# A change to a kernel

A Trainium2 kernel in Tile. Each change is traced through the code before it is run; then its result is given, and at the end why.

## The inputs

From the reference program:

~~~python
D_MODEL = 1024
BATCH = 1
SEQ = 512
DEPTH = 2
GRID_W = 64
CTX_LEN = 256
A_HEADS = 4
A_HD = 64
A_WIDTH = A_HEADS * 2 * A_HD
B_HEADS = 8
B_HD = 64
B_WIDTH = B_HEADS * B_HD
B_DECAY_RANK = 64
B_ICL_RANK = 64
B_GATE_RANK = 128
C_WIDTH = 512
N_BRANCH = 3
IN_SIZES = (A_WIDTH, A_WIDTH, A_WIDTH,
            B_WIDTH, B_WIDTH, B_WIDTH,
            B_DECAY_RANK, B_ICL_RANK, B_GATE_RANK,
            C_WIDTH, C_WIDTH, C_WIDTH,
            N_BRANCH * D_MODEL)
N_IN = 3 * A_WIDTH + 3 * B_WIDTH + B_DECAY_RANK + B_ICL_RANK + B_GATE_RANK + 3 * C_WIDTH + N_BRANCH * D_MODEL
N_EXPERTS = 16
EXPERT_FF = 1024
CAPACITY_FACTOR = 2
ROPE_THETA = 10000.0
Q_BLOCK = 128
NORM_EPS = 1e-6
GN_EPS = 64e-5
kernel_name = "hybrid_diffusion_trunk"
~~~

The reference program's inputs, by name, type and shape:

~~~text
x: float32 [1, 512, 1024]
c: float32 [1, 1024]
ctx: float32 [1, 256, 1024]
c_ctx: float32 [1024]
norm1_g: float32 [2, 1024]
norm2_g: float32 [2, 1024]
ada_w: float32 [2, 1024, 6144]
ada_b: float32 [2, 6144]
w_in: float32 [2, 1024, 7936]
q_norm_g: float32 [2, 64]
k_norm_g: float32 [2, 64]
diff_lambda: float32 [2, 4, 64]
diff_subln_g: float32 [2, 128]
rwkv_conv_w: float32 [2, 3, 1536]
rwkv_w0: float32 [2, 2, 512]
rwkv_w_up: float32 [2, 2, 64, 512]
rwkv_a0: float32 [2, 2, 512]
rwkv_a_up: float32 [2, 2, 64, 512]
rwkv_g_up: float32 [2, 128, 512]
rwkv_k_k: float32 [2, 512]
rwkv_k_a: float32 [2, 512]
rwkv_r_k: float32 [2, 8, 64]
rwkv_ln_g: float32 [2, 512]
rwkv_ln_b: float32 [2, 512]
conv_w: float32 [2, 3, 512]
w_branch: float32 [2, 3, 512, 1024]
w_out: float32 [2, 1024, 1024]
router_w: float32 [2, 1024, 16]
exp_w1: float32 [2, 16, 1024, 1024]
exp_w3: float32 [2, 16, 1024, 1024]
exp_w2: float32 [2, 16, 1024, 1024]
~~~

## The kernel

This version passes the check below. Parts that the changes do not touch are left out, as marked.

~~~python
import math
from contextlib import ExitStack
import concourse.bass as bass
import concourse.tile as tile
from concourse import mybir
from concourse.masks import make_identity
F32 = mybir.dt.float32
F32R = mybir.dt.float32r
F16 = mybir.dt.float16
BF16 = mybir.dt.bfloat16
I32 = mybir.dt.int32
AF = mybir.ActivationFunctionType
# ... lines 13 to 16 left out
P = 128
D = 1024
KT = 8
SEQ = 512
CTX = 256
N = CTX + SEQ
NB = N // P
DEPTH = 2
NE = 16
CL = SEQ // 8
CC = CTX // 8
HD = 64
CH = 64
NCH = N // CH
# ... lines 31 to 35 left out
C_Q, C_K, C_V = 0, 512, 1024
# ... lines 37 to 51 left out
class Trunk:
# ... lines 53 to 61 left out
    def mm(self, out, lhsT, rhs, start, stop):
        return self.leg(self.nc.tensor.matmul(out, lhsT, rhs, start=start, stop=stop))
# ... lines 64 to 94 left out
    def load_w(self, src, row0, nk, col0, ncol, pool=None):
        nc, pool = self.nc, pool or self.wp
        raw = self.wp.tile([P, nk, ncol], F32, name="w_raw", tag="w_raw", bufs=self.w_bufs + 1)
# ... lines 98 to 100 left out
        hi = pool.tile([P, nk, ncol], F32R, name="w_hi", tag="w_hi", bufs=self.w_bufs)
        nc.scalar.activation(hi, raw, AF.Copy)
        lo = pool.tile([P, nk, ncol], F32R, name="w_lo", tag="w_lo", bufs=self.w_bufs)
        self.lo_eng.tensor_tensor(lo, raw, hi.bitcast(F32), ALU.subtract)
        return hi, lo
    def unit(self, col, full, use, end=None, hp=None):
        tc, hp = self.tc, self.fill_hp if hp is None else hp
        with tc.high_priority(hp):
            hi, lo = self.load_w(self.i["w_in"][self.l], 0, KT, col, P)
        yield 0.0
        pairs = ((hi, self.hhi), (hi, self.hlo), (lo, self.hhi))
        for a, n in ((CTX, SEQ), (0, CTX))[:2 if full else 1]:
            ps = self.psmm.tile([P, 512], F32, name="pw", tag=self.fl_tag, bufs=self.mm_bufs[self.fl_tag])
            for k in range(KT):
# ... lines 115 to 117 left out
                if k == KT - 1:
                    with tc.high_priority(hp):
                        use(a, n, ps[:, :n])
                yield 3 * n / 2400
        if end:
            with tc.high_priority(hp):
                end()
    def piece(self, l, g, k, t):
        nc, i, tc = self.nc, self.i, self.tc
        ws = []
        with tc.high_priority(self.fill_hp):
            if k == 0:
                t["row"] = self.ada_rows(l, g, self.rp)
            for h in range(2):
                w = self.wp.tile([P, 2, 512], F32, name="ada_w", tag="w_raw", bufs=self.w_bufs + 1)
                c0 = g * 2048 + h * 1024
                nc.sync.dma_start(w.rearrange("p a n -> p (a n)"), i["ada_w"][l, k * P:(k + 1) * P, c0:c0 + 1024])
                ws.append(w)
        yield 0.0
# ... lines 137 to 144 left out
        yield 0.9
# ... lines 146 to 183 left out
    def consts(self, ctx):
        nc, tc = self.nc, self.tc
        cp = self.cp = ctx.enter_context(tc.tile_pool(reuse_waits="tile", name="const", bufs=1))
# ... lines 187 to 199 left out
    def masks(self, mk):
# ... lines 201 to 208 left out
        same, a, b = (mk.tile([P, P], F32, name=n) for n in ("mk_s", "mk_a", "mk_b"))
# ... lines 210 to 221 left out
        for h in range(2):
            hs = slice(64 * h, 64 * h + 64)
            v.tensor_copy(self.scc[hs], self.scm[hs, :, :, hs])
        for l in range(6):
            blk(a, l + 1)
            blk(b, l)
            v.tensor_tensor(a, a, b, ALU.subtract)
# ... lines 229 to 232 left out
    def layer_params(self, l, pp, ps, tag):
# ... lines 234 to 247 left out
        pt = ps.tile([P, P], F32, name="prm_t", tag=tag)
# ... lines 249 to 255 left out
        a["c1"], a["c0"], a["c02"] = d[:, 16:20], d[:, 20:24], d[:, 24:28]
        v.tensor_copy(a["c1"], cols[:, R_KA:R_KA + 4])
        v.tensor_scalar(a["c0"], cols[:, R_KA:R_KA + 4], -1.0, 1.0, ALU.mult, ALU.add)
# ... lines 259 to 263 left out
        sc = a["msc"] = cp.tile([P, 2, 2, KT], F32, name="scl", tag="scl")
        a["s1"], a["s2"], a["sh1"], a["sh2"] = sc[:, 0], sc[:, 1], mc[:, 0], mc[:, 2]
# ... lines 266 to 288 left out
    def ada_rows(self, l, g, pool):
# ... lines 290 to 292 left out
        for j in range(4):
            c0 = g * 2048 + j * 512
            for w in range(2):
                nc.sync.dma_start(row[32 * j + w:32 * j + w + 1], self.i["ada_b"][l:l + 1, c0:c0 + 512])
        return row
    def ada(self, l, g, pool, ps, tag):
# ... lines 299 to 301 left out
        for k in range(KT):
            for h in range(2):
                w = pool.tile([P, 2, 512], F32, name="ada_w", tag="ada_w", bufs=8)
                c0 = g * 2048 + h * 1024
                nc.sync.dma_start(w.rearrange("p a n -> p (a n)"), i["ada_w"][l, k * P:(k + 1) * P, c0:c0 + 1024])
# ... lines 307 to 311 left out
    def ada_load(self, l, g, pool, tag, bufs=1):
# ... lines 313 to 316 left out
        pt = ps.tile([P, 4, P], F32, name="pac", tag=tag)
# ... lines 318 to 323 left out
    def row_bcast(self, dst, rows, c, w, ps, tag):
        for j in range(2):
# ... lines 326 to 328 left out
            self.nc.scalar.activation(dst[:, j * 512:(j + 1) * 512], pb, AF.Copy)
# ... lines 330 to 341 left out
    def norm_T(self, npool, ps, xs, seg):
# ... lines 343 to 345 left out
        for k in range(KT):
# ... lines 347 to 350 left out
            sc, sh = self.s1[:, s, k:k + 1], self.sh1[:, s, k:k + 1]
# ... lines 352 to 354 left out
            nc.scalar.activation(h, src, AF.Identity, bias=sh, scale=sc)
            if False:
                nc.scalar.activation(hi, h, AF.Copy)
            else:
                v.tensor_copy(hi, h)
            (nc.gpsimd if k % 2 == 1 else v).tensor_tensor(lo, h, hi.bitcast(F32), ALU.subtract)
# ... lines 361 to 366 left out
    def conv_evac(self, dst, j, a, n, ps):
        nc = self.nc
        w = [self.cols[:, R_CONV + 12 * t + j:R_CONV + 12 * t + j + 1] for t in range(3)]
        nc.scalar.activation(dst[:, a:a + n], ps, AF.Copy, scale=w[1])
# ... lines 371 to 386 left out
        bank = lambda n: self.psmm.tile([P, 512], F32, name=n, tag="mm", bufs=self.mm_bufs["mm"])
# ... lines 388 to 391 left out
    def lora(self, full):
        nc, rp = self.nc, self.rp
        self.wal = rp.tile([P, N], F32, name="wal", tag="wal", bufs=1)
        self.sgl = rp.tile([P, N], F32, name="sgl", tag="sgl", bufs=1)
# ... lines 396 to 404 left out
    def pair(self, p, full):
# ... lines 406 to 410 left out
        def load():
            for d in range(2):
                cs = slice(p * P, (p + 1) * P)
                nc.sync.dma_start(self.ups[0:64, d], self.i["rwkv_w_up"][self.l, d, :, cs])
                nc.sync.dma_start(self.ups[64:128, d], self.i["rwkv_a_up"][self.l, d, :, cs])
        def proj(name, col, j, whole):
            def use(a, n, ps):
                if getattr(q, name, None) is None:
                    setattr(q, name, rp.tile([P, N], F32, name="p" + name, tag="p" + name, bufs=2))
                self.conv_evac(getattr(q, name), j, a, n, ps)
            return self.unit(col + p * P, whole, use, hp=self.prep_hp)
# ... lines 422 to 444 left out
        def rows(s):
            self.need(q.u["value"])
            b0, nb = SEGB[s]
            vt = q.vt[s] = rp.tile([P, 2 * nb, HD], F32, name="vt", tag=f"vt{s}")
            self.requarter(q.v[:, b0 * P:], nb, lambda c, h: vt[64 - 64 * h:128 - 64 * h, c::2])
        def rates(s):
# ... lines 451 to 479 left out
            for d in range(2):
                o = slice(None, None, 1 - 2 * d)
                nc.gpsimd.tensor_copy(lm[:, d], D[:, d, o, 32])
                v.tensor_tensor(
                    D[:, d, o], D[:, d, o], lm[:, d, :, None].to_broadcast([P, nch, 65]), ALU.subtract
                )
                nc.gpsimd.tensor_copy(f[:, d], D[:, d, o, 64 - 64 * d])
            x = slice(max(n0 - 1, 0), n0 + nch - 1)
            nc.gpsimd.tensor_tensor(q.f[:, :, x], q.f[:, :, x], q.lm[:, :, x.start + 1:x.stop + 1], ALU.add)
            nc.scalar.activation(q.f[:, :, x], q.f[:, :, x], AF.Exp, scale=S_DEC)
        def bonus(s):
            b0, nb = SEGB[s]
            a, n = b0 * P, nb * P
            if full or s:
# ... lines 494 to 499 left out
                nc.scalar.activation(
                    t, t, AF.Identity, bias=self.c02[:, p:p + 1], scale=self.c1[:, p:p + 1]
# ... lines 502 to 511 left out
    def requarter(self, src, nb, dst):
        nc = self.nc
        pt = self.psmm.tile([P, 4, P], F32, name="rq", tag="mm", bufs=self.mm_bufs["mm"])
        for b in range(nb):
            self.tr(pt[:, b], src[:, b * P:(b + 1) * P])
        for c in range(2):
            for h in range(2):
                s = pt[64 * c:64 * c + 64, :nb, 64 * h:64 * h + 64]
                if h:
                    nc.scalar.activation(dst(c, h), s, AF.Copy)
                else:
                    nc.vector.tensor_copy(dst(c, h), s)
    def window(self, q, n, emit, kb):
# ... lines 525 to 527 left out
        c0, c1 = chunks(n)
        two = lambda t: self.two(t.rearrange("p (c i) -> p c i", i=64), c0, c1)
# ... lines 530 to 543 left out
        nc.scalar.activation(
            t1, th, AF.Identity, bias=self.c0[:, p:p + 1], scale=self.c1[:, p:p + 1]
# ... lines 546 to 554 left out
        yield
# ... lines 556 to 558 left out
        for h in range(2):
            hs, ho = slice(64 * h, 64 * h + 64), slice(64 - 64 * h, 128 - 64 * h)
# ... lines 561 to 568 left out
        yield
        g.sc = rp.tile([P, 2, 2, P], F32, name="sc", tag="sc", bufs=4)
# ... lines 571 to 576 left out
        for h in range(2):
            ho = slice(64 - 64 * h, 128 - 64 * h)
            v.tensor_tensor(g.sv[ho, :, h, :nm], ps[ho, 0, :, :nm], self.scc[ho, :, :nm], ALU.mult)
        hi = lambda t: t.rearrange("p d m (h i) -> p d m h i", h=2)[:, :, :nm]
        if emit:
            hi = lambda t: t.rearrange("p d m (h i) -> p (d m) h i", h=2)
            in0 = ps[:, 1].rearrange("p d m i -> p (d m) i")[:, :, None].to_broadcast([P, 4, 2, 64])
            v.tensor_tensor(hi(g.sc), in0, hi(self.scm), ALU.mult)
        else:
            hi = lambda t: t[:, :, 0].rearrange("p d (h i) -> p d h i", h=2)
            in0 = ps[:, 1, :, 0, None].to_broadcast([P, 2, 2, 64])
            v.tensor_tensor(hi(g.sc), in0, hi(self.scm), ALU.mult)
        if n < NCH - 1:
# ... lines 590 to 595 left out
            nc.scalar.activation(g.tok[0:64], pt[0:64, :, 0::3], AF.Copy)
            nc.scalar.activation(g.tok[64:128], pt[64:128, :, 2:0:-1], AF.Copy)
        yield
# ... lines 599 to 602 left out
        nc.gpsimd.tensor_tensor(
            nb, g.sc[:, :, 0], self.ident[:, None].to_broadcast([P, 2, P]), ALU.add
        )
        x = xt = None
        for l in range(6):
# ... lines 608 to 613 left out
            if l == 0:
# ... lines 615 to 617 left out
                yield
# ... lines 619 to 623 left out
            if l < 5:
# ... lines 625 to 629 left out
                nc.scalar.activation(x, ps2, AF.Copy)
# ... lines 631 to 633 left out
            nc.scalar.activation(xt, ps, AF.Copy)
            if l < 5:
                yield
        g.xt = xt
    def value_rows(self, q, n):
        t = self.rp.tile([P, 2, 2, HD], F32, name="V", tag="V", bufs=3)
        s, z0, z1, _ = seg_chunks(n)
        for h in range(2):
            ho = slice(64 - 64 * h, 128 - 64 * h)
            self.nc.gpsimd.tensor_copy(t[ho, :, h], self.two(q.vt[s][ho], z0, z1))
        return t
    def chain(self, q, n, V, emit):
# ... lines 646 to 648 left out
        halves = [slice(0, 64), slice(64, 128)]
# ... lines 650 to 655 left out
        if n and not last:
            sf = rp.tile([P, 2, HD], F32, name="sf", tag="sf")
            fc = q.f[:, :, n - 1]
            for h, hs in enumerate(halves):
                nc.gpsimd.tensor_tensor(
                    sf[hs], V[hs, :, h], fc[hs, :, None].to_broadcast([64, 2, HD]), ALU.mult
                )
        pz = self.psz.tile([P, 2, 2, HD], F32, name="pz", tag="z")
# ... lines 664 to 669 left out
        py = self.psz.tile([P, 2, 2, HD], F32, name="py", tag="y")
        pss, yy = py[:, 0], py[:, 1]
        sa = None
        for it in range(2):
            r = rp.tile([P, 2, HD], F32R, name="zr", tag="zr", bufs=2)
            if it:
                v.tensor_tensor(r, zz, sa, ALU.subtract)
            else:
                nc.scalar.activation(r, zz, AF.Copy)
# ... lines 679 to 681 left out
            if not it:
                sa = rp.tile([P, 2, HD], F32, name="sa", tag="sa", bufs=2)
                nc.scalar.activation(sa, aa, AF.Copy)
                self.mark()
                for d in range(2):
                    self.mma(zz[:, d], g.sc[:, d, 0], sa[:, d])
# ... lines 688 to 695 left out
        if emit:
            sa = rp.tile([P, 2, HD], F32, name="sa", tag="sa", bufs=2)
            nc.scalar.activation(sa, aa, AF.Copy)
# ... lines 699 to 710 left out
        if emit:
            for d in range(2):
                self.mma(yy[:, d], g.sc[:, d, 1], sa[:, d])
# ... lines 714 to 719 left out
        if emit:
            s, z0, z1, nch = seg_chunks(n)
            if n % 4 == 0 and n < 8:
                q.y[s] = rp.tile([P, 2, nch, HD], F32, name="y", tag=f"y{s}")
            ysl = self.two(q.y[s].rearrange("p d c x -> p (d c) x"), z0, nch + z1)
            nc.scalar.activation(ysl, yy, AF.Copy)
        return out
    def readout(self, q, s):
# ... lines 728 to 733 left out
        bc = lambda t: t[:, :, :, None].to_broadcast([P, 2, nch, HD])
        v.tensor_reduce(m_, y, axis=AX.X, op=ALU.add)
        v.tensor_scalar(m_, m_, 1.0 / HD, None, ALU.mult)
        v.tensor_tensor(y, y, bc(m_), ALU.subtract)
        var = rp.tile([P, 2, nch], F32, name="var", tag=f"var{s}")
        sq = rp.tile([P, 8, HD], F32, name="ysq", tag="t512", bufs=2)
# ... lines 740 to 742 left out
        v.tensor_scalar(var, var, 1.0 / HD, GN_EPS, ALU.mult, ALU.add)
# ... lines 744 to 757 left out
    def rwkv_phase(self, full):
        nc, tc = self.nc, self.tc
        with ExitStack() as st:
            self.rp = st.enter_context(tc.tile_pool(reuse_waits="tile", name="rw", bufs=1))
# ... lines 762 to 796 left out
            def do(*fs, hp=4000):
                r = None
                with tc.high_priority(hp):
# ... lines 800 to 816 left out
            do(call(q.rates, 0), call(q.removal, 0), hp=self.prep_hp)
            ahead(0, (3,))
            do(call(q.rows, 0), hp=self.prep_hp)
            ahead(0, (6, 6, 3))
            do(call(q.rates, 1), call(q.removal, 1), call(q.rows, 1), hp=self.prep_hp)
# ... lines 822 to 824 left out
            for p, q in enumerate(pairs):
# ... lines 826 to 836 left out
                for c in range(NCH):
# ... lines 838 to 840 left out
                    s = do(lambda: self.chain(q, c, s, full or c >= 4), hp=self.hp)
# ... lines 842 to 844 left out
                    do(*when.get(c, ()), hp=self.prep_hp)
                do(call(self.readout, q, 1), hp=self.prep_hp)
# ... lines 847 to 851 left out
    hp = 9000
# ... lines 853 to 855 left out
    def conv_branch(self, p, full):
# ... lines 857 to 860 left out
        t = {}
        def first(a, n, ps):
            if "cg" not in t:
                t["cg"] = rp.tile([P, N], F32, name="cg", tag="st0")
            nc.scalar.activation(t["cg"][:, a:a + n], ps, AF.Copy)
        def second(a, n, ps):
            cg = t["cg"]
            if "y" not in t:
                t["y"] = rp.tile([P, N], F32, name="cy", tag="st1")
            y = t["y"]
            v.tensor_tensor(cg[:, a:a + n], cg[:, a:a + n], ps, ALU.mult)
            nc.scalar.activation(y[:, a:a + n], cg[:, a:a + n], AF.Copy, scale=cw[1])
            v.scalar_tensor_tensor(
                y[:, a + 1:a + n], cg[:, a:a + n - 1], cw[0], y[:, a + 1:a + n], ALU.mult, ALU.add
            )
            v.scalar_tensor_tensor(
                y[:, a:a + n - 1], cg[:, a + 1:a + n], cw[2], y[:, a:a + n - 1], ALU.mult, ALU.add
            )
        def third(a, n, ps):
            v.tensor_tensor(t["y"][:, a:a + n], t["y"][:, a:a + n], ps, ALU.mult)
        def end():
            nc.sync.dma_start(self.ycd[p][:, a0:], t["y"][:, a0:])
        return [
            self.unit(C_CG + p * P, full, first),
            self.unit(C_XV + p * P, full, second),
            self.unit(C_BG + p * P, full, third, end),
        ]
    held = (6, 3)
    def gates(self, j, branches, full):
        nc = self.nc
        a0 = 0 if full else CTX
        def one(b):
            t = {}
            def use(a, n, ps):
                if not t:
                    t["g"] = self.rp.tile([P, N], F32, name="gt", tag=f"st{b % 2}")
                nc.scalar.activation(t["g"][:, a:a + n], ps, AF.Tanh, scale=0.5)
            def end():
                nc.sync.dma_start(self.gd[b][j][:, a0:], t["g"][:, a0:])
            return self.unit(C_GATE + b * D + j * P, full, use, end)
        return [one(b) for b in branches]
    def attn_consts(self, ap):
        nc, i, l = self.nc, self.i, self.l
        v = nc.vector
        rt = ap.tile([P, 2, 4, HD], F32, name="rt")
        nc.sync.dma_start(rt, i["rope"].rearrange("t (b p) d -> p t b d", p=P))
        self.gain, self.rope = {}, {}
        for n in ("q", "k"):
            g = ap.tile([P, HD], F32, name=f"g_{n}")
            nc.sync.dma_start(g, i[f"{n}_norm_g"][l].partition_broadcast(P))
            r = ap.tile([P, 2, 4, HD], F32, name=f"r_{n}")
            v.tensor_tensor(r[:, 0], rt[:, 0], g[:, None].to_broadcast([P, 4, HD]), ALU.mult)
            for h in range(2):
                hs, ho = slice(32 * h, 32 * h + 32), slice(32 - 32 * h, 64 - 32 * h)
                v.tensor_tensor(
                    r[:, 1, :, hs], rt[:, 1, :, hs], g[:, None, ho].to_broadcast([P, 4, 32]), ALU.mult
                )
            self.gain[n], self.rope[n] = g, r
        lv = ap.tile([P, 4, HD], F32, name="lv")
        nc.sync.dma_start(lv.rearrange("p a b -> p (a b)"), i["diff_lambda"][l].rearrange("a b -> (a b)").partition_broadcast(P))
        pr = ap.tile([P, 2, HD], F32, name="lpr")
        v.tensor_tensor(pr, lv[:, 0:4:2], lv[:, 1:4:2], ALU.mult)
        e = ap.tile([P, 2], F32, name="le")
        v.tensor_reduce(e, pr, axis=AX.X, op=ALU.add)
        nc.scalar.activation(e, e, AF.Exp)
        self.nlam = ap.tile([P, 1], F32, name="nlam")
        v.tensor_tensor(self.nlam, e[:, 1:2], e[:, 0:1], ALU.subtract)
        v.tensor_scalar(self.nlam, self.nlam, -self.lam_init, None, ALU.add)
    def w_in_tm(self, col, blocks, evac):
        ws = [self.load_w(self.i["w_in"][self.l], 4 * P * j, 4, col, 256) for j in range(2)]
        for b in blocks:
            pt = self.psmm.tile([P, 512], F32, name="pt", tag="mm")[:, :256]
            ts = slice(b * P, (b + 1) * P)
            for k in range(KT):
                hi, lo = ws[k // 4]
                for n, (h, w) in enumerate(((self.hhi, hi), (self.hhi, lo), (self.hlo, hi))):
                    self.mm(pt, h[:, k, ts], w[:, k % 4], k == 0 and n == 0, k == KT - 1 and n == 2)
            evac(b, pt)
            yield
    def qk_rows(self, n, hp, blocks):
# ... lines 941 to 947 stand in the diff
            sq = ap.tile([P, 4, HD], F32, name="asq", tag="asq", bufs=2)
            nc.scalar.activation(sq, pv, AF.Square)
            nc.scalar.activation(x[:, b], pv, AF.Copy)
            v.tensor_reduce(ss[:, b], sq, axis=AX.X, op=ALU.add)
        yield from self.w_in_tm((C_Q if n == "q" else C_K) + 256 * hp, blocks, evac)
        s_ = ss[:, b0:]
        v.tensor_scalar(s_, s_, 1.0 / HD, NORM_EPS, ALU.mult, ALU.add)
        rn = self.rsqrt(ap, s_, [P, nb, 4], "ar")
        xb = x[:, b0:]
        v.tensor_tensor(xb, xb, rn[:, :, :, None].to_broadcast([P, nb, 4, HD]), ALU.mult)
        if b0 == 0:
            g = self.gain[n][:, None, None].to_broadcast([P, 2, 4, HD])
            v.tensor_tensor(x[:, 0:2], x[:, 0:2], g, ALU.mult)
        for b in range(2, NB):
            c, s = (self.rope[n][:, t, b - 2] for t in range(2))
            t = ap.tile([P, 4, HD], F32, name="rot", tag="rot", bufs=2)
            for h in range(2):
                hs, ho = slice(32 * h, 32 * h + 32), slice(32 - 32 * h, 64 - 32 * h)
                nc.gpsimd.tensor_tensor(
                    t[:, :, hs], x[:, b, :, ho], s[:, None, hs].to_broadcast([P, 4, 32]), ALU.mult
                )
            v.tensor_tensor(x[:, b], x[:, b], c[:, None].to_broadcast([P, 4, HD]), ALU.mult)
            v.tensor_tensor(x[:, b], x[:, b], t, ALU.add)
        return x
    def attention(self, full):
        nc, tc = self.nc, self.tc
        with ExitStack() as st:
            ap = self.ap = self.rp = st.enter_context(tc.tile_pool(reuse_waits="tile", name="at", bufs=1))
            self.mm_bufs, self.fl_tag = {"mm": 2}, "mm"
            self.psmm = st.enter_context(tc.tile_pool(reuse_waits="tile", name="apm", bufs=2, space=PSUM))
# ... lines 978 to 993 stand in the diff
            fill = rows(1)
            for _ in self.head_start(heads[0]):
                next(fill, None)
            seq = [(h, n, b) for h in range(4) for n, b in enumerate(order)]
            late = [u for b, j in self.late for u in self.gates(j, (b,), full)]
            late = (c for u in late for c in u)
            due, per = 0.0, self.late_per[self.l]
            def more(t):
                nonlocal due
                due += t
                while due > 0:
                    c = next(late, None)
                    if c is None:
                        break
                    due -= c
            for j in range(len(seq) + 1):
                if j < len(seq):
                    h, n, b = seq[j]
                    self.head_scores(heads[h], b)
                if j:
                    h, n, b = seq[j - 1]
                    next(fill, None)
                    if h >= self.late_from:
                        more(per if b > 1 else per / 2)
                    self.head_block(heads[h], b)
                    if n == self.at_end and h:
                        self.head_end(heads[h - 1], h - 1)
                    if n == self.at_start[h]:
                        if h == 1:
                            for _ in fill:
                                pass
                        for _ in self.head_start(heads[h + 1]):
                            if next(fill, self) is self:
# ... lines 1027 to 1033 stand in the diff
        qb, h2 = t["qb"], t["h2"]
        t["o"] = ap.tile([P, NB, P], F32, name="o", tag="o", bufs=2)
# ... lines 1036 to 1042 stand in the diff
                if name == "xq" and b0 < qb[0]:
                    continue
                pt = self.psmm.tile([P, 4, P], F32, name="qkt", tag="mm")
                for b in range(nb):
                    self.tr(pt[:, b], t[name][:, b0 + b, 2 * h2:2 * h2 + 2])
                pv = pt[:, :nb].rearrange("p b t -> p (b t)")
                for m in range(2):
                    r, ro = slice(64 * m, 64 * m + 64), slice(64 - 64 * m, 128 - 64 * m)
                    if name == "xk":
                        nc.scalar.activation(k2[m][r, ts], pv[r], AF.Copy)
                        v.tensor_tensor(k2[m][ro, ts], pv[r], k2[m][r, ts].bitcast(F32), ALU.subtract)
                    else:
# ... lines 1055 to 1073 stand in the diff
            sm = ap.tile([P, 1], F32, name="sm", tag="sm", bufs=4) if m else t["sum"][:, b:b + 1]
            nc.scalar.activation(pr[:, :nk], sc[:, :nk], AF.Exp, bias=mx, accum_out=sm)
            maps.append((pr, sm))
        t[b] = maps
    def head_block(self, t, b):
        nc, ap, v = self.nc, self.ap, self.nc.vector
        xv, o = t["xv"], t["o"]
        nk = CTX if b < 2 else N
        (p0, s0), (p1, s1) = t[b]
        c = ap.tile([P, 1], F32, name="c", tag="c", bufs=2)
        v.reciprocal(c, s1)
        v.scalar_tensor_tensor(c, c, s0, self.nlam, ALU.mult, ALU.mult)
        v.scalar_tensor_tensor(p0[:, :nk], p1[:, :nk], c, p0[:, :nk], ALU.mult, ALU.add)
        wT = ap.tile([P, NB, P], F32, name="wT", tag="wT", bufs=2)
        for b0, nb in ((0, 2),) if nk == CTX else ((0, 4), (4, 2)):
            pt = self.pst.tile([P, 4, P], F32, name="wt", tag="t")
            for bb in range(nb):
                self.tr(pt[:, bb], p0[:, (b0 + bb) * P:(b0 + bb + 1) * P])
            nc.scalar.copy(wT[:, b0:b0 + nb], pt[:, :nb])
        po = self.pst.tile([P, P], F32, name="po", tag="t")
        vs = slice(128 * t["h2"], 128 * t["h2"] + 128)
        for kb in range(nk // P):
            self.mm(po, wT[:, kb], xv[:, kb, vs], kb == 0, kb == nk // P - 1)
        osq = ap.tile([P, P], F32, name="osq", tag="osq")
        nc.scalar.activation(osq, po, AF.Square, accum_out=t["oss"][:, b:b + 1])
        v.tensor_copy(o[:, b], po)
    def head_end(self, t, h):
        nc, ap, v = self.nc, self.ap, self.nc.vector
        o, qb = t["o"], t["qb"]
        s_, r0 = t["oss"][:, qb[0]:], t["sum"][:, qb[0]:]
        v.reciprocal(r0, r0)
        v.tensor_tensor(s_, s_, r0, ALU.mult)
        v.scalar_tensor_tensor(s_, s_, 1.0 / P, r0, ALU.mult, ALU.mult)
        v.tensor_scalar(s_, s_, NORM_EPS, None, ALU.add)
        rn = self.rsqrt(ap, s_, [P, len(qb)], "or")
        v.tensor_tensor(rn, rn, r0, ALU.mult)
        ya = ap.tile([P, N], F32, name="ya", tag="ya")
        for b in qb:
            self.at_on.tensor_scalar(o[:, b], o[:, b], rn[:, b - qb[0]:b - qb[0] + 1], None, ALU.mult)
        for b0, nb in ((0, 2), (2, 4)):
            if b0 < qb[0]:
                continue
            pt = self.psmm.tile([P, 4, P], F32, name="ot", tag="mm")
            for bb in range(nb):
                self.tr(pt[:, bb], o[:, b0 + bb])
            nc.scalar.activation(
                ya[:, b0 * P:(b0 + nb) * P], pt[:, :nb].rearrange("p b t -> p (b t)"), AF.Copy, scale=self.subg
            )
        a0 = qb[0] * P
        nc.scalar.dma_start(self.yad[h][:, a0:], ya[:, a0:])
    def merge(self, gp, full):
        nc, tc, l = self.nc, self.tc, self.l
        v = nc.vector
        a0 = 0 if full else CTX
        segs = ((0, CTX, SEQ), (1, 0, CTX)) if full else ((0, CTX, SEQ),)
        with ExitStack() as st:
            mp = st.enter_context(tc.tile_pool(reuse_waits="tile", name="mg", bufs=1))
            self.psrt = self.rst.enter_context(
                tc.tile_pool(reuse_waits="tile", name="rtps", bufs=2, space=PSUM, side="right"))
            self.psmm = st.enter_context(tc.tile_pool(reuse_waits="tile", name="mgp", bufs=5, space=PSUM))
            self.mm_bufs = {"mm": 5}
            nt = N - a0
            tk = lambda t, a, n: t[..., a - a0:a - a0 + n]
            mt = lambda dt, n: mp.tile([P, nt], dt, name=n, tag="m", bufs=17)
            m = [mt(F32, "m") for _ in range(KT)]
            mhi, mlo = [None] * KT, [None] * KT
            branches = ((1, self.ybd), (2, self.ycd), (0, self.yad))
            order = [b for b in (2, 3, 4, 5, 0, 1) if b * P >= a0]
            with tc.tile_pool(reuse_waits="tile", name="br", bufs=2, side="right") as bp:
                for b, src in branches:
                    hl = bp.tile([P, 2, 4, nt], F32R, name="yhl", tag="hl")
                    hi, lo = hl[:, 0], hl[:, 1]
                    for p in range(4):
                        y = bp.tile([P, nt], F32, name="y", tag="y")
                        nc.sync.dma_start(y, src[p][:, a0:])
                        nc.scalar.activation(hi[:, p], y, AF.Copy)
                        v.tensor_tensor(lo[:, p], y, hi[:, p].bitcast(F32), ALU.subtract)
                    for jp in range(4):
                        wh, wl = self.load_w(self.i["w_branch"][l, b], 0, 4, jp * 256, 256)
                        for j2 in range(2):
                            j = 2 * jp + j2
                            js = slice(j2 * P, j2 * P + P)
# ... lines 1156 to 1169 left out
                            if b == 0:
                                hi_, lo_ = mhi[j], mlo[j] = mt(F32R, "mhi"), mt(F32R, "mlo")
                                nc.scalar.activation(hi_, m[j], AF.Copy)
                                v.tensor_tensor(lo_, m[j], hi_.bitcast(F32), ALU.subtract)
# ... lines 1174 to 1189 left out
            for half, blocks in ((0, lat), (1, lat), (1, ctx), (0, ctx))[:4 if full else 2]:
# ... lines 1191 to 1197 left out
                for b in blocks:
                    x = self.xs[b]
                    ts = slice(b * P - a0, b * P - a0 + P)
                    for c in ws:
                        cs = slice(c * 256, (c + 1) * 256)
                        po = self.psmm.tile([P, 256], F32, name="po", tag="mm", bufs=self.mm_bufs["mm"])
                        for k in range(KT):
                            wh, wl = ws[c][k // 4]
                            for n_, (mm_, w) in enumerate(((mhi, wh), (mhi, wl), (mlo, wh))):
                                self.mm(po, mm_[k][:, ts], w[:, k % 4], k == 0 and n_ == 0, k == KT - 1 and n_ == 2)
# ... lines 1208 to 1222 left out
    def routing(self, full):
# ... lines 1224 to 1229 left out
        pt = self.psmm.tile([P, 2, NE], F32, name="psh", tag="mm", bufs=self.mm_bufs["mm"])
# ... lines 1231 to 1237 left out
        self.lg = self.psrt.tile([P, NB, NE], F32, name="lg", tag="lg", bufs=1)
        self.lgn = self.xp.tile([P, NB, NE], F32, name="lgn", tag="lgn")
    def route(self, b, pool):
# ... lines 1241 to 1245 left out
        for j in range(2):
            pt = self.psrt.tile([P, 4, P], F32, name="pht", tag="rt")
            h = pool.tile([P, 4, P], F32, name="h2", tag="h2", bufs=2)
# ... lines 1249 to 1263 left out
    def router(self, s, mp):
# ... lines 1265 to 1271 left out
        v.tensor_tensor(a, lg, bc(mx), ALU.subtract)
# ... lines 1273 to 1276 left out
        pt = self.psrt.tile([NE, 4, P], F32, name="pat", tag="rt")
        for b in range(n):
            nc.tensor.transpose(pt[:, b], a[:, b], self.ident)
        at = mp.tile([NE, n * P], F32, name="at")
# ... lines 1281 to 1292 left out
        pt = self.psrt.tile([P, 4, NE], F32, name="ppt", tag="rt")
# ... lines 1294 to 1296 left out
    def experts(self, full):
# ... lines 1298 to 1300 left out
        blocks = list(range(B0, NB))
        streams = ((0, 2, 4), (1, 0, 2)) if full else ((0, 2, 4),)
        with ExitStack() as st:
# ... lines 1304 to 1313 left out
            ep = st.enter_context(tc.tile_pool(reuse_waits="tile", name="ex", bufs=1))
# ... lines 1315 to 1320 left out
            for b in self.xs:
                xhi[b] = ep.tile([P, D], F32R, name=f"xhi{b}")
                nc.scalar.activation(xhi[b], self.xn[b], AF.Copy)
                xlo[b] = self.xq.tile([P, D], F32R, name=f"xlo{b}", tag="xn", bufs=len(self.xs) + 1)
                (nc.gpsimd if b in (2, 3) else v).tensor_tensor(xlo[b], self.xn[b], xhi[b].bitcast(F32), ALU.subtract)
# ... lines 1326 to 1359 left out
    def gather(self, grp, full, streams, post, aff, xhi, xlo):
# ... lines 1361 to 1363 left out
        es = slice(4 * grp, 4 * grp + 4)
# ... lines 1365 to 1381 left out
        for s, b0, nb in streams:
            for k in range(KT):
                ks = slice(k * P, (k + 1) * P)
                one, cap, c0 = ((gl, CL, 0), (gc, CC, CL))[s]
# ... lines 1386 to 1389 left out
                nc.scalar.activation(
                    g.xin[:, k, :, c0:c0 + cap], pt, AF.Identity,
                    bias=self.sh2[:, s, k:k + 1], scale=self.s2[:, s, k:k + 1],
                )
        for pr in range(2):
# ... lines 1395 to 1397 left out
            nc.scalar.activation(g.gt[:, pr], pt.rearrange("p b t -> p (b t)"), AF.Copy)
        if full:
# ... lines 1400 to 1402 left out
            nc.scalar.activation(g.gct, pt.rearrange("p b t -> p (b t)"), AF.Copy)
        g.gcol = ep.tile([P, 3], F32, name="gcol", tag="gcol", bufs=2)
        pt = psg.tile([P, 3, NE], F32, name="pga", tag="g")
# ... lines 1406 to 1410 left out
        for e in range(4):
            ge = 4 * grp + e
            hs = slice(64 * (e % 2), 64 * (e % 2) + 64)
            v.tensor_copy(g.gcol[hs, e // 2:e // 2 + 1], pt[hs, e // 2, ge:ge + 1])
            if full:
                qs = slice(32 * e, 32 * e + 32)
# ... lines 1417 to 1429 left out
    def hidden(self, ge, full, g):
# ... lines 1431 to 1436 left out
        for c in range(4):
            w1, w3 = self.load_e("exp_w1", ge, c), self.load_e("exp_w3", ge, c)
            for kk in range(2):
                k = 2 * c + kk
                for nh in range(2):
                    ns = slice(nh * 512, nh * 512 + 512)
                    self.mm(ph[0:64, ns], xl[:, k], w1[:, kk, ns], k == 0, k == 7)
                    self.mm(ph[64:128, ns], xl[:, k], w3[:, kk, ns], k == 0, k == 7)
            if full:
                for kk in range(2):
                    k = 2 * c + kk
                    for j in range(4):
                        w = (w1, w3)[j // 2]
                        ns = slice((j % 2) * 512, (j % 2) * 512 + 512)
                        self.mm(pc[32 * j:32 * j + 32], xc[:, k], w[:, kk, ns], k == 0, k == 7)
        hid = ep.tile([96, 1024], F32, name="hid", tag="hid")
        for nh in range(2):
            ns = slice(nh * 512, nh * 512 + 512)
# ... lines 1455 to 1457 left out
        if full:
            sc = ep.tile([64, 512], F32, name="sc", tag="s", bufs=2)
            nc.scalar.activation(sc, pc[0:64], AF.Silu)
            for j in range(2):
                v.tensor_tensor(
                    hid[64:96, j * 512:(j + 1) * 512], sc[32 * j:32 * j + 32], pc[64 + 32 * j:96 + 32 * j], ALU.mult
                )
        return hid
    def output(self, ge, full, hid, g, g2r):
# ... lines 1467 to 1477 left out
        py = self.psy.tile([P, 512], F32, name="py", tag="py")
# ... lines 1479 to 1493 left out
        for nh in range(2):
            ns = slice(nh * 512, nh * 512 + 512)
# ... lines 1496 to 1499 left out
        if full:
# ... lines 1501 to 1504 left out
            for nh in range(2):
                ns = slice(nh * 512, nh * 512 + 512)
# ... lines 1507 to 1512 left out
    def scatter(self, y, gcol, g2r, gt, b0, nb, by_block=False):
# ... lines 1514 to 1516 left out
        for nh in range(2):
# ... lines 1518 to 1520 left out
            nc.scalar.activation(hi, yn, AF.Copy)
            (v if by_block else self.ylo_eng[nh]).tensor_tensor(lo, yn, hi.bitcast(F32), ALU.subtract)
# ... lines 1523 to 1532 left out
    def run(self):
        nc, tc = self.nc, self.tc
        with ExitStack() as st:
            self.consts(st)
            dp = st.enter_context(tc.tile_pool(name="dram", bufs=1, space=DRAM))
            self.xd = dp.tile([N, D], F32, name="xd")
            self.yad, self.ybd, self.ycd = (
                [dp.tile([P, N], F32, name=f"{n}{p}") for p in range(4)] for n in ("yad", "ybd", "ycd")
            )
            self.ard = [[dp.tile([P, 512], F32, name=f"ard{l}_{g}") for g in range(3)] for l in range(DEPTH)]
            self.gd = [[dp.tile([P, N], F32, name=f"gd{b}_{j}") for j in range(KT)] for b in range(3)]
# ... lines 1544 to 1566 left out
    def layer(self, l, full):
# ... lines 1568 to 1570 left out
        with ExitStack() as st:
            self.wp = pool(st, "w", 2)
            hp = pool(st, "hT")
            self.hhi, self.hlo = (hp.tile([P, KT, N], F32R, name=n) for n in ("hhi", "hlo"))
            with ExitStack() as st2:
# ... lines 1576 to 1578 left out
                if l == 0:
                    with tc.high_priority(self.start_hp):
                        self.cond_cols()
                        self.xs = {b: npool.tile([P, D], F32, name=f"x{b}") for b in range(NB)}
                        for b in range(NB):
# ... lines 1584 to 1600 left out
            if l:
                for b in range(NB):
# ... lines 1603 to 1622 left out
def rope_tables():
    import numpy as np
    half = HD // 2
# ... lines 1626 to 1632 left out
def kernel(**inputs):
    import numpy as np
    import concourse.bacc as bacc
    from concourse.bass_utils import run_bass_kernel_spmd
# ... lines 1637 to 1647 left out
~~~

## The check

Each version is built for the chip and then run in the instruction-level simulator with its race detector on. The run must end, and the outputs must be finite and agree with the reference within bounds. A version can fail by a data race, a semaphore race, a deadlock, NaN or inf, wrong values, a read of memory that it has not written, or a refusal by the build. The simulator fills memory that was never written with NaN and refuses most reads of bytes that still belong to an earlier tile. Tile gives a tile its slot at its first write; tiles of one tag take their slots in the order in which the code first writes them, while other ready work may be reordered; a deadlock over slots is found when the kernel is built.

## Change 1, to the kernel above

~~~diff
--- before.py
+++ after.py
@@ -941,7 +941,7 @@
         nc, ap = self.nc, self.ap
         v = nc.vector
         nb, b0 = len(blocks), blocks[0]
-        x = ap.tile([P, NB, 4, HD], F32, name=f"x{n}", tag=f"x{n}", bufs=2)
+        x = ap.tile([P, NB, 4, HD], F32, name=f"x{n}", tag=f"x{n}", bufs=2 if n == "k" else 1)
         ss = ap.tile([P, NB, 4], F32, name="ass", tag="ass", bufs=2)
         def evac(b, pt):
             pv = pt.rearrange("p (m d) -> p m d", d=HD)
@@ -978,16 +978,23 @@
             self.pss = st.enter_context(tc.tile_pool(reuse_waits="tile", name="aps", bufs=2, space=PSUM))
             self.pst = st.enter_context(tc.tile_pool(reuse_waits="tile", name="apt", bufs=2, space=PSUM))
             self.attn_consts(ap)
+            self.qlo = [[ap.tile([P, N], F32R, name=f"ql{a}{m}") for m in range(2)] for a in range(2)]
+            for a in range(2):
+                for m in range(2):
+                    nc.gpsimd.memset(self.qlo[a][m][64 - 64 * m:128 - 64 * m].bitcast(F32), 0.0)
             qb = list(range(NB)) if full else list(range(2, NB))
             heads = {}
             def rows(hp):
                 xk = yield from self.qk_rows("k", hp, list(range(NB)))
+                xv = ap.tile([P, NB, 256], F32, name="xv", tag="xv", bufs=2)
+                values = self.w_in_tm(
+                    C_V + 256 * hp, range(NB), lambda b, pt: nc.scalar.activation(xv[:, b], pt, AF.Copy))
+                if hp:
+                    yield from values
                 xq = yield from self.qk_rows("q", hp, qb)
-                xv = ap.tile([P, NB, 256], F32, name="xv", tag="xv", bufs=2)
                 for h2 in range(2):
                     heads[2 * hp + h2] = {"xk": xk, "xq": xq, "xv": xv, "h2": h2, "qb": qb}
-                yield from self.w_in_tm(
-                    C_V + 256 * hp, range(NB), lambda b, pt: nc.scalar.activation(xv[:, b], pt, AF.Copy))
+                yield from values
             order = qb[2:] + qb[:2] if full else qb
             for _ in rows(0):
                 pass
@@ -1027,7 +1034,7 @@
                                 more(per / 4)
             more(1e9)
             self.head_end(heads[3], 3)
-    at_start, at_end = (0, 1, 1, 9), 0
+    at_start, at_end = (0, 2, 1, 9), 0
     late_from, late_per = 1, (3.0, 3.0)
     def head_start(self, t):
         nc, ap, v = self.nc, self.ap, self.nc.vector
@@ -1036,7 +1043,7 @@
         t["oss"], t["sum"] = (ap.tile([P, NB], F32, name=n, tag=n, bufs=2) for n in ("oss", "sum"))
         k2 = t["k"] = [ap.tile([P, N], F32R, name="ks", tag=f"ks{m}", bufs=2) for m in range(2)]
         q2 = t["q"] = [ap.tile([P, N], F32R, name="qs", tag=f"qs{m}", bufs=2) for m in range(2)]
-        ql = t["ql"] = ap.tile([P, N], F32R, name="ql", tag="ql", bufs=2)
+        ql = t["ql"] = self.qlo[h2]
         for b0, nb in ((0, 2), (2, 4)):
             ts = slice(b0 * P, (b0 + nb) * P)
             for name in ("xk", "xq"):
@@ -1055,19 +1062,19 @@
                         q = q2[m][r, ts]
                         nc.scalar.activation(q, pv[r], AF.Copy, scale=HD ** -0.5)
                         nc.gpsimd.tensor_copy(q2[m][ro, ts], q.bitcast(F32))
-                        v.scalar_tensor_tensor(ql[r, ts], pv[r], HD ** -0.5, q.bitcast(F32), ALU.mult, ALU.subtract)
+                        v.scalar_tensor_tensor(ql[m][r, ts], pv[r], HD ** -0.5, q.bitcast(F32), ALU.mult, ALU.subtract)
                 yield
     def head_scores(self, t, b):
         nc, ap, v = self.nc, self.ap, self.nc.vector
         nk = CTX if b < 2 else N
         maps = []
         for m in range(2):
-            r, bs = slice(64 * m, 64 * m + 64), slice(b * P, b * P + P)
+            bs = slice(b * P, b * P + P)
             sc = self.pss.tile([P, 1024], F32, name="sc", tag="s")
             for c0 in range(0, nk, 512):
                 c1 = min(c0 + 512, nk)
                 self.mm(sc[:, c0:c1], t["q"][m][:, bs], t["k"][m][:, c0:c1], True, False)
-                self.mm(sc[:, c0:c1], t["ql"][r, bs], t["k"][m][r, c0:c1], False, True)
+                self.mm(sc[:, c0:c1], t["ql"][m][:, bs], t["k"][m][:, c0:c1], False, True)
             mx = ap.tile([P, 1], F32, name="mx", tag="mx", bufs=4)
             v.tensor_reduce(mx, sc[:, :nk], axis=AX.X, op=ALU.max, negate=True)
             pr = ap.tile([P, N], F32, name="pr", tag=f"pr{m}", bufs=2)
~~~

### Trace

**Step 1. Hunks in order.**
- `qk_rows`: tag `xq` goes from 2 slots to 1; `xk` keeps 2.
- `attention`: four tiles `ql00`, `ql01`, `ql10`, `ql11` [128, 768] F32R, with one 64-partition half of each zeroed on GpSimd.
- `rows`: for `hp` = 1 the order becomes k, v, q; for `hp` = 0 it stays k, q, v.
- `at_start`: entry for head 1 goes from 1 to 2.
- `head_start`: `ql` is `self.qlo[h2]`, a list over m; the tag `ql` (2 slots) goes.
- `head_start` write: `ql[m][r, ts]`.
- `head_scores`: the second matmul contracts over 128 partitions in place of 64.

**Step 2. Space.** `xq` loses one slot: 6·4·64·4 = 6144 bytes per partition. `ql` loses 2·3072 = 6144. Four new tiles add 4·3072 = 12288. The net change is 0. The new names are distinct and carry no tag; `name=f"x{b}"` and `name=f"xhi{b}"` in the passing code keep several such tiles live together in one pool, so each name gets its own slot.

**Step 3. One slot for `xq`: is the second tile first written before the last read of the first is issued?** The readers of the first `xq` are `head_start(heads[0])` and `head_start(heads[1])`. Were `xq` of `hp` = 1 written earlier in the code, its evacuation would wait for head 1's transposes. Those need `mm` slots, queued behind the unevacuated `pt` tiles, which would be a cycle. So the calls of `next(fill)` are counted.
- `fill` yields once per block: trips 1–6 are k, 7–12 are v, and trip 13 is q's first block, where `x[:, b]` of the new `xq` is first written.
- Full: `head_start` yields 4 times, since `yield` sits inside the `name` loop. Head 0's start takes trips 1–4. At j = 1 trip 5 runs, then `n == at_start[0]` = 0 starts head 1 with trips 6–9. Trips 10–12 come at n = 1–3, trip 13 at n = 4.
- Not full: `xq` with b0 = 0 is skipped, so 3 yields. Trips 1–3, then 4, then 5–7 in head 1's start; n = 1–3 give 8–10; head 1's n = 0, 1, 2 give 11, 12, 13.

In both cases trip 13 follows every read of the old tile. The v-before-q swap supplies this: with the old order q would have begun at trip 7, inside head 1's start. The first `rows(0)` pass writes the first `xq` before anything reads it.

**Step 4. Is `heads[2]` filled before use?** It is assigned after `qk_rows("q", ...)` returns. At (h, n) = (1, 2) the code drains `fill` by `for _ in fill: pass`, then calls `head_start(heads[2])`. `head_scores` first meets head 2 when seq[j−1] is (1, 5) in the full layer or (1, 3) in the other; both are later than (1, 2). Head 3 starts at (2, 1), scored from the end of head 2. The final `yield from values` for `hp` = 1 meets an exhausted generator and yields nothing; `xv` is completely issued by trip 12. For `hp` = 0 `values` is not begun until after q, as before.

**Step 5. Does the later drain let the late units meet the `w_hi` slots in a cycle?** A w_in_tm call holds two hi and two lo tiles over its blocks, and a late unit holds one of each. `w_bufs` is set in lines left out. In the full layer a unit takes 8·0.64 + 8·0.32 = 7.7 µs of `due`. Calls at n = 0, 1, 2 give 9, so unit 0 ends inside the n = 2 call and unit 1 loads there, with q block 5 (trip 18) still to come. Unit 1 can take unit 0's slots: all of unit 0's matmuls are issued by then, and none depends on trip 18. So live tiles peak at 2 + 1, as the old code had with a unit opened beside v's weights.

In the other layer a unit takes 5.1 µs: unit 0 ends at n = 1, unit 1 opens there, and q's two weight tiles load at trip 13. v's tiles are fully used at trip 12. The peak is again 2 + 1, and the n = 2 call adds five steps to unit 1's two, short of its eight, so no third unit loads. An open unit holds one `mm` bank; the other serves the q blocks, evacuated one by one. No printed line adds a cycle.

**Step 6. Other tags under the shifted start.** `ks` and `qs` have two slots; head 2 takes head 0's, whose scores are all issued before (1, 2). `o`, `oss`, `sum` of head 0 are last used in `head_end(heads[0])` at (1, 0), before (1, 2). Head 1's end is at (2, 0), before head 3's start at (2, 1). These close.

**Step 7. Reuse of `qlo` by parity.** Heads 0 and 2 share `qlo[0]`. Head 2 writes at (1, 2), after head 0's last scores; head 1 meanwhile reads `qlo[1]`. Head 3 writes `qlo[1]` at (2, 1), after head 1's last scores. These are persistent tiles, so no slot is awaited, and the write-after-read edges are tracked per access, with semaphores.

**Step 8. Contents over 128 partitions.** For m = 0, r = 0–63 is written by `scalar_tensor_tensor` and 64–127 is zeroed by `64 - 64 * m:128 - 64 * m`; for m = 1 they swap. Later heads rewrite only r, so the zeros last. `k2[m][ro]` holds the finite k residual, written for all 768 columns, so the extra products are 0 and the sum is still low-q times high-k. In the other layer columns 0–255 of r are unwritten, but `bs` runs only over b in `qb` = 2–5. The unwritten columns are never read.

**Step 9. Legality.** The memset goes to SBUF from GpSimd, 64 partitions starting at 0 or 64, through an F32 view of an F32R tile. Could the builder demand that an F32R operand's writer round? The Trainium skill does not say; zero is exact in any rounding, and the printed code shows no direct precedent for such a write. The new matmul has both operands at partitions 0–127, F32R, 512 or 256 columns into one bank. The Trainium skill's PSUM page limits an output to one bank; the `c0` steps of 512 respect that. Start and stop flags are as before: the first matmul clears, the second adds. The vector instruction still has one PSUM input, with both inputs and output on r.

**Step 10. Weighing.** No fault was found on the printed lines. The riskiest access is the single `xq` slot, closed by the trip count: 13 comes after head 1's start. Next is the zeroed half read by the full-height matmul, closed by the memset. A residual doubt remains over the F32 view and the unseen `w_bufs`. The forecast is a pass.

Verdict before the run: it passes the check (chance of passing: 82 in 100).

### Result

The version passed the check. It also gave the right result on a Trainium2 chip.

## Why change 1 passed

A near version deadlocked:

~~~text
DeadlockException: Deadlock detected!
Tile w_hi_12732 (needed by I-12733, InstActivation from kernel.py::102) is waiting for a slot of tag 'w_hi' (without tag= or offset=, a tile's tag is its name) of pool 'w' (bufs=3); all of that tag's slots are held by w_hi_12340, w_hi_12346, w_hi_12726.
Tile xq_12336 (needed by I-12377, InstActivation from kernel.py::950) is waiting for a slot of tag 'xq' (without tag= or offset=, a tile's tag is its name) of pool 'at' (bufs=1); all of that tag's slots are held by xq_11590.
[cut]
~~~

From that version to this one:

~~~diff
--- before.py
+++ after.py
@@ -987,10 +987,13 @@
             def rows(hp):
                 xk = yield from self.qk_rows("k", hp, list(range(NB)))
+                xv = ap.tile([P, NB, 256], F32, name="xv", tag="xv", bufs=2)
+                values = self.w_in_tm(
+                    C_V + 256 * hp, range(NB), lambda b, pt: nc.scalar.activation(xv[:, b], pt, AF.Copy))
+                if hp:
+                    yield from values
                 xq = yield from self.qk_rows("q", hp, qb)
-                xv = ap.tile([P, NB, 256], F32, name="xv", tag="xv", bufs=2)
                 for h2 in range(2):
                     heads[2 * hp + h2] = {"xk": xk, "xq": xq, "xv": xv, "h2": h2, "qb": qb}
-                yield from self.w_in_tm(
-                    C_V + 256 * hp, range(NB), lambda b, pt: nc.scalar.activation(xv[:, b], pt, AF.Copy))
+                yield from values
             order = qb[2:] + qb[:2] if full else qb
             for _ in rows(0):
@@ -1032,5 +1035,5 @@
             more(1e9)
             self.head_end(heads[3], 3)
-    at_start, at_end = (0, 1, 1, 9), 0
+    at_start, at_end = (0, 2, 1, 9), 0
     late_from, late_per = 1, (3.0, 3.0)
     def head_start(self, t):
~~~

The break point is `bufs=2 if n == "k" else 1`: where unevacuated q blocks can fill both `mm` banks, the second `xq` must not be first written before `head_start(heads[1])` has issued its last transpose of the first. The rule is the stated slot rule: same-tag tiles get slots in code order; with one slot, the next waits for release by every reader of the one before.

Near version, full layer: `fill` gives six k trips, then q. Head 0's start takes trips 1–4, the next block trip 5. Head 1's start yields four times, after (0, xk), (0, xq), (2, xk), (2, xq), taking trips 6–9. Trip 7, q's first evacuation, precedes head 1's transposes of `xq` blocks 2–5. The message shows it: `xq_12336`, needed by the `Copy` into `x[:, b]`, waits on `xq_11590`. Those transposes likely starve for the two `mm` banks held by unevacuated q blocks; the cut message does not print that link. The `w_hi` wait is likely downstream: its holders `w_hi_12340` and `w_hi_12346` follow `xq_12336` closely and look like q's weights, which the stalled matmuls cannot release.

`if hp: yield from values` puts six v trips before q, so the first write of the second `xq` is trip 13, after head 1's start in both layers. The earlier passing kernel had two `xq` slots.

The trace in hindsight. Step 3 decided it: its counts recompute, four yields in the full layer and three in the other, trip 13 for q's first block, trip 7 under the old order. Step 5's unit times (7.68 and 5.12 µs) and 2 + 1 peak also recompute. Step 5 rested on `w_bufs`, which is left out; the near message gives `bufs=3` for `w_hi`, matching that peak. Step 9's doubt over the F32 memset view is settled: the build accepted it, and the chip run gave the right result.

To carry over. To keep as a check: when a tag loses a slot in interleaved generators and the pending reads share PSUM slots with the writer, count the trips and check that the next tile's first write comes after the last read of the old tile in code order, in every layer variant.
